# A change to a kernel

A Trainium2 kernel in Tile. Each change is traced through the code before it is run; then its result is given, and at the end why.

## The inputs

From the reference program:

~~~python
D_MODEL = 1024
BATCH = 1
SEQ = 512
DEPTH = 2
MIX_WIDTH = 2 * D_MODEL
HEAD_DIM = 64
BLOCK = 128
SWA_HEADS = (MIX_WIDTH // 4) // HEAD_DIM
SWA_KV_HEADS = SWA_HEADS // 4
SWA_WINDOW = 128
FOX_HEADS = (MIX_WIDTH // 4) // HEAD_DIM
SSM_HEAD_DIM = 64
SSM_HEADS = (MIX_WIDTH // 2) // SSM_HEAD_DIM
SSM_GROUPS = 2
SSM_STATE = 128
SSM_CONV = 4
SSM_CHUNK = 128
MEM_TOKENS = 256
MEM_HEADS = 4
MEM_HEAD_DIM = D_MODEL // MEM_HEADS
ROPE_THETA = 10000.0
EPS = 1e-6
NEG_INF = -1e30
SWA_W = SWA_HEADS * HEAD_DIM
SWA_KV_W = SWA_KV_HEADS * HEAD_DIM
FOX_W = FOX_HEADS * HEAD_DIM
SSM_W = SSM_HEADS * SSM_HEAD_DIM
SSM_BC_W = SSM_GROUPS * SSM_STATE
SSM_CONV_W = SSM_W + 2 * SSM_BC_W
IN_SPLITS = (SWA_W, SWA_KV_W, SWA_KV_W, SWA_W,
             FOX_W, FOX_W, FOX_W, FOX_HEADS, FOX_W,
             SSM_W, SSM_CONV_W, SSM_HEADS)
IN_W = SWA_W + 2 * SWA_KV_W + SWA_W + 4 * FOX_W + FOX_HEADS + SSM_W + SSM_CONV_W + SSM_HEADS
GRID_W = 64
CTX_LEN = 256
NA_HEADS = 6
def setup_inputs(seed=0):
    out = dict(first_inputs(seed))
    for name, value in second_inputs(seed + 1).items():
        if name != "x":
            out[name + "_2"] = value
    return out
def setup_inputs(seed=0):
    import zlib
    import numpy as np
    out = dict(_drawn_inputs(seed))
    spreads = {}
    factors = {'swa_sinks': 8.0,
     'ssm_norm_w': 2.934,
     'norm_xq_w': 8.0,
     'norm_mem_w': 8.0,
     'ctx_2': 2.879,
     'na_q_norm_2': 8.0,
     'na_k_norm_2': 8.0,
     'na_rpb_2': 6.704,
     'hg_norm_2': 2.961}
    for name, (base, spread) in spreads.items():
        noise = np.random.default_rng([zlib.crc32(name.encode()), seed]).standard_normal(out[name].shape)
        drawn = base * np.exp(spread * noise) if base else spread * noise
        out[name] = jnp.asarray(drawn.astype(out[name].dtype))
    for name, factor in factors.items():
        out[name] = (out[name] * factor).astype(out[name].dtype)
    return out
~~~

## The kernel

This version passes the check below. Parts that the changes do not touch are left out, as marked.

~~~python
import math
from contextlib import ExitStack, contextmanager
import numpy as np
import concourse.bass as bass
import concourse.tile as tile
from concourse import mybir
F32 = mybir.dt.float32
F32R = mybir.dt.float32r
BF = mybir.dt.bfloat16
I32 = mybir.dt.int32
U32 = mybir.dt.uint32
U8 = mybir.dt.uint8
AF = mybir.ActivationFunctionType
OP = mybir.AluOpType
AX = mybir.AxisListType
PSUM = bass.MemoryType.PSUM
P = 128
D = 1024
T = 512
KT = D // P
DEPTH = 2
NEG = -1.0e30
BIG = 1.0e37
EPS = 1e-6
O_QA, O_KA, O_VA, O_GA = 0, 512, 640, 768
O_QB, O_KB, O_VB, O_FB, O_GB = 1280, 1792, 2304, 2816, 2824
O_Z, O_XBC, O_DT = 3336, 4360, 5896
PAIR = [h for j in range(4) for h in (j, 4 + j)]
def _pieces(w, nf=1):
    k, n = w.shape
    c = nf * P
    return np.ascontiguousarray(w.reshape(k // P, P, n // c, c).transpose(2, 1, 0, 3).reshape(n // c, P, -1))
def _cols(v):
    return np.ascontiguousarray(v.reshape(-1, P).T)
def _bc(v):
    return np.ascontiguousarray(np.broadcast_to(v.reshape(1, -1), (P, v.size)))
def _heads(base, order, hd=64):
    return np.concatenate([np.arange(base + h * hd, base + (h + 1) * hd) for h in order])
def _const1():
# ... lines 40 to 54 left out
    c["sgn"] = np.tile(np.concatenate([-np.ones(8), np.ones(16)]).astype(f)[None], (P, 1))
# ... lines 56 to 60 left out
    rope = np.concatenate([np.tile(cos, (4, 1)), np.tile(np.concatenate([-sin, sin], 0), (2, 1))], 1)
    return c, b, np.ascontiguousarray(rope)
def _pack(c):
    off, o = {}, 0
    for k, v in c.items():
        off[k] = (o, v.shape[1])
        o += v.shape[1]
    return np.ascontiguousarray(np.concatenate(list(c.values()), 1)), off
def _layout(inp):
    g = {k: np.asarray(v) for k, v in inp.items()}
    A = {}
# ... lines 72 to 118 left out
NACOL = np.arange(64)
NA_WS = np.clip(NACOL - 8, 0, 48)
NA_KS = [0, 8, 24, 32]
LV = (1, 2, 4, 8, 16)
NAORD = np.concatenate([np.arange(16), np.arange(32, 48), np.arange(16, 32), np.arange(48, 64)])
# ... lines 124 to 147 left out
def _rpb(r):
    ci, ri = np.arange(P) // 8, np.arange(P) % 8
    u, rk = np.arange(48), np.arange(8)
    dr = rk[None, None, :] - ri[:, None, None] + 7
    dc = np.clip(u[None, :, None] - 16 - ci[:, None, None] + 15, 0, 30)
    return np.ascontiguousarray(r[:, dr, dc].transpose(1, 0, 2, 3).reshape(P, 6 * 384))
def _layout2(g, A, vec, cst):
# ... lines 155 to 162 left out
    for l in range(DEPTH):
# ... lines 164 to 175 left out
        wr = np.concatenate([g["w_router_2"][l], np.zeros((D, 16), w.dtype)], 1)
        A[f"wr{l}"] = np.ascontiguousarray(wr.reshape(KT, P, 32).transpose(1, 0, 2).reshape(P, -1))
        for nm, key in (("eg", "w_exp_gate_2"), ("eu", "w_exp_up_2")):
            A[f"{nm}{l}"] = np.ascontiguousarray(
# ... lines 180 to 185 left out
        for nm, key in (("q", "na_q_norm_2"), ("k", "na_k_norm_2")):
            vec[f"w{nm}{l}"] = np.ascontiguousarray(np.tile(g[key][l][NAORD], 2)[:, None])
        vec[f"hgn{l}"] = np.ascontiguousarray(np.tile(g["hg_norm_2"][l], 2)[:, None])
        vec[f"cw2{l}"] = np.ascontiguousarray(
            g["conv_w_2"][l].reshape(3, 2, P).transpose(2, 1, 0).reshape(P, 6))
EW = 11
FILL_NA = (0, 1) * 6
FILL_H = (1, (0, 1, 0, 1, 0, 1, 0), 1, 0)
def feat(x):
    return [x[:, k] for k in range(KT)]
class _K:
    def __init__(self, ctx, tc, A, off, boff):
        self.tc, self.nc, self.A = tc, tc.nc, A
        self.n = self.ns = 0
        self.off, self.boff = off, boff
        self.packs = {}
        self.queue, self.early = [], []
        self.side, self.due = iter(()), 0
        e = ctx.enter_context
        self.pools = {"one": e(tc.tile_pool(name="p_one", bufs=1)),
                      "y": e(tc.tile_pool(name="p_y", bufs=8, reuse_waits="tile"))}
        self.ps = e(tc.tile_pool(name="ps", bufs=1, space=PSUM))
        self.ps_bufs = {"g": 2, "s": 2, "t": 2, "o": 1, "a": 1}
    @contextmanager
    def scope(self, **bufs):
        self.ns += 1
        with ExitStack() as st:
            for nm, n in bufs.items():
                self.pools[nm] = st.enter_context(self.tc.tile_pool(name=f"p{self.ns}_{nm}", bufs=n, reuse_waits="tile"))
            yield
        for nm in bufs:
            del self.pools[nm]
    def nm(self, base="t"):
        self.n += 1
        return f"{base}_{self.n}"
    def tl(self, tag, shape, dt=F32):
        return self.pools[tag].tile(shape, dt, name=self.nm(tag), tag=tag)
    def one(self, name, shape, dt=F32):
        return self.pools["one"].tile(shape, dt, name=name, tag=name)
    def sm(self, name, shape, dt=F32):
        return self.pools["sm"].tile(shape, dt, name=self.nm(name), tag=name)
    def s1(self, name, shape, dt=F32):
        return self.pools["s1"].tile(shape, dt, name=self.nm(name), tag=name)
    def pt(self, tag, shape=None, dt=F32):
        return self.ps.tile(shape or [P, 512], dt, name=self.nm("ps" + tag), tag=tag, bufs=self.ps_bufs[tag])
    def pack(self, pool, *names):
        for n in names:
            t = self.pools[pool].tile([P, self.A[n].shape[1]], F32, name=n + "_sb", tag=n)
            self.nc.sync.dma_start(t, self.A[n])
            self.packs[n] = t
    def c(self, k):
        n, o, w = self.off[k]
        return self.packs[n][:, o:o + w]
    v = c
    def consts(self):
        nc = self.nc
        self.pack("one", "const2", "vec2")
        self.idf = self.c("id")
        self.onesf = self.one("onesf", [P, P])
        nc.vector.memset(self.onesf, 1.0)
    def consts1(self):
        self.pack("s1", "const1", "vec1")
        w = self.A["constb"].shape[1]
        cb = self.s1("cstb", [P, w], BF)
        self.nc.gpsimd.dma_start(cb, self.A["constb"])
        self.band0b, self.bandb, self.causb, self.idb, selb = (cb[:, o:o + n] for o, n in self.boff.values())
        self.selb = selb[:72]
    def rsqrt(self, ss, n, scale, out=None):
        a = self.s1("rq_a", [P, 36])[:, :n]
        self.nc.vector.tensor_scalar(a, ss, scale, EPS, OP.mult, OP.add)
        return self.newton(a, n, out)
# ... lines 257 to 291 left out
    def to_feat(self, src, nt, dst, tag, ss=None):
        nc = self.nc
        xs = [[self.tl(tag, [P, 512]) for _ in range(2)] for _ in range(nt)]
        for s in range(2):
            for i in range(nt):
                nc.sync.dma_start(xs[i][s], src[i * P:(i + 1) * P, s * 512:(s + 1) * 512])
                if ss is not None:
                    j = self.tl("tg", [P, 512])
                    nc.scalar.activation(j, xs[i][s], AF.Square, accum_out=ss[:, s * nt + i:s * nt + i + 1])
        for k in range(KT):
            ps = self.pt("t")[:, :nt * P]
            for i in range(nt):
# ... lines 304 to 311 left out
        def push(k=None):
            nonlocal acc, wait
            if k is None and tag == "ac":
                return acc, wait
            if wait is not None and wait is not acc:
                self.nc.vector.tensor_tensor(acc, acc, wait, OP.add)
            if k is None:
                return (acc,)
            sq = self.tl(tag if acc is None else "t", [P, 512])[:, :nt * P]
            acc = sq if acc is None else acc
            self.nc.scalar.activation(sq, x[k], AF.Square, scale=1.0 if w is None else w[:, k:k + 1])
            wait = sq
        return push
    def all_sums(self, x, nt, tag="ac"):
        push = self.sums(x, nt, None, tag)
        for k in range(KT):
            push(k)
        return push()
    def over_features(self, pq, *sums):
        cols = [[c[:, i:i + P] for c in s] for s in sums for i in range(0, s[0].shape[-1], P)]
        mm = [(n, c[j]) for j in range(2) for n, c in enumerate(cols) if j < len(c)]
        for i, (n, c) in enumerate(mm):
            self.nc.tensor.matmul(pq[:, n:n + 1], c, self.onesf[:, :1], start=i == 0, stop=i == len(mm) - 1)
        return len(cols)
    def fold(self, *sums):
        pq = self.pt("t")
        n = self.over_features(pq, *sums)
        return self.rsqrt(pq[:, :n], n, 1.0 / D)
    def row_of(self, rs, nt, tag="t"):
        pb = self.pt("t")[:, :nt * P]
        for i in range(nt):
            self.nc.tensor.transpose(pb[:, i * P:(i + 1) * P], rs[:, i:i + 1].to_broadcast([P, P]), self.idf)
        rb = self.tl(tag, [P, 512])[:, :nt * P]
        self.nc.scalar.activation(rb, pb, AF.Copy)
        return rb
    def pair(self, tag, w):
        if w <= 256:
            hl = self.tl(tag, [P, 2, 256], F32R)
            return hl[:, 0, :w], hl[:, 1, :w]
        return self.tl(tag, [P, 512], F32R)[:, :w], self.tl(tag, [P, 512], F32R)[:, :w]
    def norm(self, x, nt, wcol, bcol=None, tag="h", keep=None, rb=None, ps=None):
        out = []
        for _ in self.norm_steps(out, x, nt, wcol, bcol, tag, keep, rb, ps):
            pass
        return out
    def norm_steps(self, out, x, nt, wcol, bcol=None, tag="h", keep=None, rb=None, ps=None):
        nc = self.nc
        if rb is None:
            rb = self.row_of(self.fold(self.all_sums(feat(x), nt) if ps is None else ps), nt)
            yield
        for k in range(KT):
            t = self.tl("t", [P, 512])[:, :nt * P]
            nc.vector.scalar_tensor_tensor(t, x[:, k], wcol[:, k:k + 1], rb, OP.mult, OP.mult)
# ... lines 365 to 376 left out
    def load(self, src):
        nc = self.nc
        w = src.shape[-1]
        raw = self.tl("wr", [P, 1024])[:, :w]
        nc.sync.dma_start(raw, src)
        hi = self.tl("wh", [P, 1024], F32R)[:, :w]
        nc.scalar.activation(hi, raw, AF.Copy)
        lo = self.tl("wl", [P, 1024], F32R)[:, :w]
        nc.vector.tensor_tensor(lo, raw, hi, OP.subtract)
        return hi, lo
    def ahead(self, src, *tiles):
        self.early += [self.load(src[p]) for p in tiles]
    def mm3(self, ps, a, b, first, last):
        t = self.nc.tensor
        t.matmul(ps, a[0], b[0], start=first, stop=False)
        t.matmul(ps, a[0], b[1], start=False, stop=False)
        t.matmul(ps, a[1], b[0], start=False, stop=last)
    def gemm(self, *args):
        for _ in self.steps(*args):
            pass
    def later(self, *args):
        g = self.steps(*args)
        self.queue.append(g)
        return g
    def fill(self, n=1):
        while n and self.queue:
            if next(self.queue[0], None) is None:
                self.queue.pop(0)
            else:
                n -= 1
    def aside(self):
        self.due += 1
        if self.due % 2 == 0:
            for _ in range(2):
                next(self.side, None)
    def until(self, g):
        while g in self.queue:
            self.fill()
    def steps(self, src, tiles, sets, cb, nf=1, first=0):
        kk = len(sets[0])
        tiles = list(tiles)
        order = [[(p, s)] for p in tiles[first:] for s in reversed(range(len(sets)))] if first else \
            [[(p, s)] for p in tiles for s in range(len(sets))]
        if first:
            order = [[(p, s)] for s in range(1, len(sets)) for p in tiles[:first]] + \
                [[(p, 0) for p in tiles[:first]]] + order
        w = {}
        for group in order:
# ... lines 425 to 428 left out
            for f in range(nf):
# ... lines 430 to 435 left out
                for (p, s), ps in zip(group, out):
                    cb(p * nf + f, s, ps)
            if group[-1][1] == (0 if first else len(sets) - 1):
                self.aside()
                yield True
    def gate(self, ps, out):
        t = self.tl("tg", [P, 512])[:, :ps.shape[-1]]
        self.nc.scalar.activation(t, ps, AF.Tanh, scale=0.5)
        self.nc.vector.scalar_tensor_tensor(out, t, 1.0, ps, OP.add, OP.mult)
    def hilo(self, src, tag):
        hi, lo = self.pair(tag, src.shape[-1])
        self.nc.scalar.activation(hi, src, AF.Copy)
        self.nc.vector.tensor_tensor(lo, src, hi, OP.subtract)
        return hi, lo
    def tokens(self, src, nt, dst):
        pp = self.pt("t")[:, :nt * P]
        for i in range(nt):
            self.nc.tensor.transpose(pp[:, i * P:(i + 1) * P], src[:, i * P:(i + 1) * P], self.idf)
        self.nc.scalar.activation(dst, pp.rearrange("p (i d) -> p i d", i=nt), AF.Copy)
    def add_to(self, x, *sums):
        def cb(f, s, ps):
            self.nc.vector.tensor_tensor(x[:, f], x[:, f], ps, OP.add)
            for push in sums:
                push(f)
        return cb
    def mixer1(self, l, x, ps, rb):
        nc = self.nc
        A = self.A
# ... lines 464 to 469 left out
        def small(k, t):
            rows4.append((k, t))
            if len(rows4) == 4:
                for k, t in rows4:
                    ten.matmul(pz[32 * (k % 4):32 * (k % 4) + 32], ws[:, k], t, start=k < 4, stop=k >= 4)
                rows4.clear()
        self.ahead(wf, 0, 1)
        hT = self.norm(x, 4, self.v(f"nmix{l}"), keep=small, rb=rb, ps=ps)
        V = []
        def cb_v(f, s, ps):
            t = self.tl("tg", [P, 512])
            act.activation(t, ps, AF.Copy)
            o = self.tl("f2", [P, 4, P])
            self.tokens(t, 4, o)
            V.append(o)
# ... lines 485 to 489 left out
        def cb_rope(f, s, ps):
            sw = self.tl("tg", [P, 512])
            for b in range(4):
                act.activation(sw[b * 32:(b + 1) * 32], ps[(b ^ 1) * 32:(b ^ 1) * 32 + 32], AF.Copy)
            o = self.tl("f2", [P, 512])
            vec.tensor_tensor(o, ps, rope, OP.mult)
            pool.tensor_tensor(sw, sw, rops, OP.mult)
            vec.tensor_tensor(o, o, sw, OP.add)
            qk.append(o)
        def cb_gate(lst):
            def cb(f, s, ps):
                o = self.tl("f2", [P, 512])
                self.gate(ps, o)
                lst.append(o)
            return cb
# ... lines 505 to 537 left out
        vec.tensor_scalar(nacs, cm[:, :, 8:], -1.0, None, OP.mult)
        parts = self.s1("parts", [P, 4, 72], BF)
        r = self.s1("res24", [P, 4, 24])
        vec.tensor_copy(parts[:, :, :24], cm)
        vec.tensor_tensor(r, cm, parts[:, :, :24], OP.subtract)
        vec.tensor_copy(parts[:, :, 24:48], r)
        vec.tensor_tensor(r, r, parts[:, :, 24:48], OP.subtract)
        vec.tensor_copy(parts[:, :, 48:], r)
        pr = self.pt("t", [P, 512], BF)
        for i in range(4):
            ten.transpose(pr[:72, i * P:(i + 1) * P], parts[:, i], self.idb)
        rows = self.s1("rows", [72, 512], BF)
        vec.tensor_copy(rows, pr[:72])
# ... lines 551 to 564 left out
                    for i2 in range(2):
                        i = 2 * ip + i2
                        k0 = max(i - 1, 0) * P
                        n = 256 if i else P
                        ten.matmul(s3[:, i2, 256 - n:], qT[j][a * 64:a * 64 + 64, i * P:(i + 1) * P],
                                   kT[a * 64:a * 64 + 64, k0:k0 + n], start=False, stop=i2 == 1)
                    m = self.sm("mx", [P, 2])
                    vec.tensor_reduce(m, s3, AX.X, OP.max)
                    nmx = self.sm("nmx", [P, 2])
                    vec.tensor_scalar(nmx, m, -0.125, nsink[:, hh:hh + 1], OP.mult, OP.min)
                    p3 = self.tl("t", [P, 2, 256])
                    den = self.sm("den", [P, 4])
                    for i2 in range(2):
                        act.activation(p3[:, i2], s3[:, i2], AF.Exp, bias=nmx[:, i2:i2 + 1], scale=0.125,
                                       accum_out=den[:, i2:i2 + 1])
                    act.activation(den[:, 2:4], nmx, AF.Exp, bias=self.v(f"sink{l}")[:, hh:hh + 1])
                    vec.tensor_tensor(den[:, :2], den[:, :2], den[:, 2:4], OP.add)
                    rd = self.sm("rd", [P, 2])
                    vec.reciprocal(rd, den[:, :2])
                    for i2 in range(2):
                        vec.tensor_scalar(p3[:, i2], p3[:, i2], rd[:, i2:i2 + 1], None, OP.mult)
                    p2.append(p3)
                for i2 in range(2):
                    i = 2 * ip + i2
                    self.weigh(po[:, i * P:(i + 1) * P], [p[:, i2] for p in p2],
                               [(b * P, va[:, i - 1 + b]) for b in range(0 if i else 1, 2)])
            y = self.tl("t", [P, 512])
            self.gemm(wf, [10 + j], [hT], cb_gate(ga))
            vec.scalar_tensor_tensor(y, po, 0.5, ga[j], OP.mult, OP.mult)
            y0.append(self.hilo(y, "y"))
        self.side = self.adaln(l)
        kq = []
        def cb_keep(f, s, ps):
            o = self.tl("f2", [P, 512])
            act.activation(o, ps, AF.Copy)
            kq.append(o)
        for j in range(4):
            self.gemm(wf, [14 + j, 18 + j], [hT], cb_keep)
        gb, y1 = [], []
        self.gemm(wf, range(22, 26), [hT], cb_gate(gb))
        self.gemm(A[f"w_o{l}0"], range(4), [y0], self.add_to(x), 2)
        for j in range(4):
            po = self.pt("o")
            for i in range(4):
                n = (i + 1) * P
                ss = []
                for a in range(2):
                    h = 2 * j + a
                    s_ = self.pt("s")[:, :n]
                    ten.matmul(s_, self.selb[:, h:h + 1].to_broadcast([72, P]), rows[:, :n], start=True, stop=False)
                    ten.matmul(s_[:, i * P:], self.idb, self.causb, start=False, stop=False)
                    ten.matmul(s_, kq[2 * j + 1][a * 64:a * 64 + 64, i * P:(i + 1) * P],
                               kq[2 * j][a * 64:a * 64 + 64, :n], start=False, stop=True)
                    ss.append(s_)
                pr_ = self.softmax_rows(ss, n, 0.125)
                self.weigh(po[:, i * P:(i + 1) * P], pr_, [(kt * P, vb[j][:, kt]) for kt in range(i + 1)])
            y = self.tl("t", [P, 512])
            vec.scalar_tensor_tensor(y, po, 0.5, gb[j], OP.mult, OP.mult)
            y1.append(self.hilo(y, "y"))
        cv = self.s1("cvh", [P, 12, 5])
        vec.tensor_scalar(cv, self.v(f"conv{l}").rearrange("p (f j) -> p f j", f=12), 0.5, None, OP.mult)
        bc, xg = [], []
        def cb_conv(f, s, ps):
            k = f - 26
# ... lines 629 to 638 left out
            vec.scalar_tensor_tensor(o, th, 1.0, a_, OP.add, OP.mult)
            (bc if k < 4 else xg).append(o)
        self.gemm(wf, range(26, 38), [hT], cb_conv)
        zg = []
        ys = []
        for g in range(2):
# ... lines 645 to 648 left out
            for c in range(4):
                pp = self.pt("t")
                for ft in range(4):
                    ten.transpose(pp[:, ft * P:(ft + 1) * P], xg[4 * g + ft][:, c * P:(c + 1) * P], self.idf)
                o = self.tl("f2", [P, 8, 64])
                vec.tensor_tensor(o, pp.rearrange("p (h d) -> p h d", h=8),
# ... lines 655 to 657 left out
            for c in range(4):
# ... lines 659 to 692 left out
                for ft in range(4):
                    f = 4 * g + ft
                    xv = xg[f][:, cs]
                    vec.scalar_tensor_tensor(xv, xv, self.v(f"dsk{l}")[:, f:f + 1], py[:, ft], OP.mult, OP.add)
                if c < 3:
# ... lines 698 to 714 left out
        for f in range(8):
            vec.scalar_tensor_tensor(zg[f], zg[f], 0.5, xg[f], OP.mult, OP.mult)
            push(f)
            w = self.v(f"nssm{l}")[:, f:f + 1]
# ... lines 719 to 723 left out
        def cb_y(f, s, ps):
            t = self.tl("tg", [P, 512])
            vec.tensor_tensor(t, ps, rb, OP.mult)
            pool.tensor_tensor(x[:, f], x[:, f], t, OP.add)
            push(f)
# ... lines 729 to 748 left out
    def memory_in(self, l, mem):
        ten, vec, act = self.nc.tensor, self.nc.vector, self.nc.scalar
        mT = []
        for k in range(KT):
            ps = self.pt("t")[:, :256]
            for i in range(2):
# ... lines 755 to 761 left out
    def memory_kv(self, l, mT, between):
        A = self.A
        act = self.nc.scalar
        kT, vm = [], []
        def cbk(f, s, ps):
            if f % 2 == 0:
                kT.append(self.tl("f2", [P, 512]))
            act.activation(kT[-1][:, (f % 2) * 256:(f % 2) * 256 + 256], ps, AF.Copy)
        def cbv(f, s, ps):
            if f % 2 == 0:
                vm.append(self.tl("f2", [P, 2, 2, P]))
            t = self.tl("tg", [P, 512])[:, :256]
            act.activation(t, ps, AF.Copy)
            self.tokens(t, 2, vm[-1][:, f % 2])
        for n, cb in (("k", cbk), ("v", cbv)):
            for _ in self.steps(A[f"w_m{n}{l}"], range(8), [mT], cb):
                next(between, None)
        return kT, vm
    def memory1(self, l, x, mT, ps, cx):
        nc = self.nc
        A = self.A
# ... lines 783 to 786 left out
        def cbq(f, s, ps):
            o = self.tl("f2", [P, 512])
            act.activation(o, ps, AF.Copy)
            qT.append(o)
# ... lines 791 to 820 left out
    def final_norm(self, ps):
        nc = self.nc
        pq = self.pt("t")[:, :8]
        self.over_features(pq, *ps)
        rr = self.one("rfin", [P, 2, 4])
        a = self.s1("rq_a", [P, 36])[:, :8]
        m = self.s1("rq_m", [P, 8])
        nc.vector.tensor_scalar(m, pq, 1.0 / D, None, OP.mult)
        nc.vector.tensor_scalar(a[:, :4], m[:, :4], EPS, None, OP.add)
        nc.vector.scalar_tensor_tensor(a[:, 4:], a[:, :4], EPS, m[:, 4:], OP.mult, OP.add)
        self.newton(a, 8, rr.rearrange("p v i -> p (v i)"))
        return rr
    def softmax_rows(self, ss, n, scale):
        vec = self.nc.vector
        w = len(ss)
        m = self.sm("mx", [P, 2])
        for a, s_ in enumerate(ss):
# ... lines 838 to 849 left out
    def weigh(self, po, ps, blocks):
        ten = self.nc.tensor
        for b0 in range(0, len(blocks), 2):
            bl = blocks[b0:b0 + 2]
            pp = self.pt("t")
# ... lines 855 to 857 left out
            pT = self.tl("t", [P, 512])
            w = 2 * len(bl) * P
            self.nc.scalar.activation(pT[:, :w], pp[:, :w], AF.Copy)
            for i, (_, v) in enumerate(bl):
                for a in range(2):
                    ten.matmul(po[a * 64:a * 64 + 64], v[:, a * 64:a * 64 + 64],
                               pT[:, (2 * i + a) * P:(2 * i + a + 1) * P],
                               start=b0 + i == 0, stop=b0 + i == len(blocks) - 1)
    def consts2(self):
        nc, A = self.nc, self.A
        self.hm = self.one("hm", [P, 5 * 32], U8)
        hm = self.tl("t", [P, 512])[:, :5 * 32]
        nc.sync.dma_start(hm, A["hmask"])
        nc.vector.tensor_copy(self.hm, hm)
        cc = self.v("cc").rearrange("p (k v) -> p k v", v=2)
        th = self.sm("cth", [P, 8, 2])
        nc.scalar.activation(th, cc, AF.Tanh, scale=0.5)
        hc = self.sm("chf", [P, 8, 2])
        nc.vector.tensor_scalar(hc, cc, 0.5, None, OP.mult)
        self.cs = self.one("cs", [P, 8, 32])
        nc.vector.memset(self.cs, 0.0)
        nc.vector.scalar_tensor_tensor(self.cs[:, :, :2], th, 1.0, hc, OP.add, OP.mult)
        lbl = self.v("lbl")
        self.lb = self.one("lb", [P, 2, 6])
        nc.vector.tensor_tensor(self.lb[:, 0], lbl[:, :6], lbl[:, 6:], OP.subtract)
        nc.vector.tensor_tensor(self.lb[:, 1], lbl[:, 6:], lbl[:, :6], OP.subtract)
        nc.scalar.activation(self.lb, self.lb, AF.Exp)
        nc.vector.tensor_scalar(self.lb, self.lb, BIG, 1.0, OP.min, OP.add)
        nc.vector.reciprocal(self.lb, self.lb)
        self.mod = [self.one(f"mod{l}", [P, 6, 8, 2]) for l in range(DEPTH)]
    def adaln(self, l):
        nc = self.nc
        bm = self.v(f"bm{l}")
        for s in range(3):
            ps = self.pt("a")
            for n in range(16):
                hf, k = n // 8, n % 8
                raw = self.tl("wm", [P, 1024])
                nc.sync.dma_start(raw, self.A[f"wm{l}"][s * 16 + n])
                for j in range(4):
                    nc.tensor.matmul(ps[32 * j:32 * j + 32, hf * 256:hf * 256 + 256], self.cs[:, k],
                                     raw[:, j * 256:(j + 1) * 256], start=k == 0, stop=k == 7)
                yield
            row = self.tl("t", [P, 512])
            nc.scalar.activation(row, ps, AF.Copy)
            pq = self.pt("a")
            for b in range(4):
                nc.tensor.transpose(pq[:, b * P:(b + 1) * P], row[:, b * P:(b + 1) * P], self.idf)
            nc.vector.tensor_tensor(
                self.mod[l][:, 2 * s:2 * s + 2].rearrange("p m (h b) v -> p (m h) b v", h=2),
                pq.rearrange("p (b j r) -> p j b r", b=4, j=4)[:, :, :, :2],
                bm[:, 16 * s:16 * s + 16].rearrange("p (j b) -> p j b", j=4)[:, :, :, None].to_broadcast([P, 4, 4, 2]),
                OP.add)
    def mod_cols(self, l, v, n, w):
        a = self.sm("mA", [P, 8])
        b = self.sm("mB", [P, 8])
        m = self.mod[l]
        self.nc.vector.scalar_tensor_tensor(a, m[:, n + 1, :, v], 1.0, w, OP.add, OP.mult)
        self.nc.vector.tensor_copy(b, m[:, n, :, v])
        return a, b
    def add_gated(self, l, n, x, cx, *sums):
        def cb(f, s, ps):
            dst = (x if s == 0 else cx)[:, f]
            self.nc.vector.scalar_tensor_tensor(dst, ps, self.mod[l][:, n, f, s:s + 1], dst, OP.mult, OP.add)
            if sums:
                sums[s](f)
        return cb
    def mixer2(self, l, x, cx, need, rows, prev):
# ... lines 926 to 942 left out
        both = [hT, hcT]
        mine = both if need else [hT]
        seg = [slice(0, 512), slice(512, 768)]
        bycol = lambda a: a.rearrange("p (c r) -> p r c", r=8)
        byrow = lambda a: a.rearrange("p (r c) -> p r c", r=8)
        V = []
# ... lines 949 to 966 left out
        if rows is not None:
            rw = self.row_of(rows[:, 0], 4)
            for k in range(KT):
                vec.scalar_tensor_tensor(x[:, k], x[:, k], w[:, k:k + 1], rw, OP.mult, OP.mult)
        cos = self.tl("f3", [P, 512])
# ... lines 972 to 980 left out
        for nm, f0 in (("k", 3), ("q", 6)):
            sets = both if nm == "k" else mine
            raws = []
            pss = self.pt("o")
            def cb(f, s, ps, f0=f0, raws=raws, pss=pss, ns=len(sets)):
                if s == 0:
                    raws.append(self.tl("e3", [P, 768]))
                n = 4 if s == 0 else 2
                act.activation(raws[-1][:, seg[s]], ps, AF.Copy)
                sq = self.tl("tg", [P, 512])[:, :n * P]
                act.activation(sq, raws[-1][:, seg[s]], AF.Square)
                for i in range(n):
                    c = (f - f0) * 12 + s * 8 + 2 * i
                    ten.matmul(pss[:, c:c + 2], sq[:, i * P:(i + 1) * P], self.c("ind2"),
                               start=f == f0 and s == 0 and i == 0, stop=f == f0 + 2 and s == ns - 1 and i == n - 1)
            self.gemm(vf, range(f0, f0 + 3), sets, cb)
            nb = 6 if len(sets) == 2 else 4
            ss = self.sm("ssn", [P, 36])
            s3 = ss[:, :6 * nb].rearrange("p (f c) -> p f c", f=3)
# ... lines 1000 to 1002 left out
            for f in range(3):
# ... lines 1004 to 1007 left out
                o = self.tl("f3", [P, 768])
                for s in range(len(sets)):
                    i0, n = (0, 4) if s == 0 else (4, 2)
                    pb = self.pt("t")[:, :n * P]
# ... lines 1012 to 1024 left out
        I, got = [], []
        def cbi(f, s, ps):
            if s == 0:
                I.append(self.tl("v", [P, 9, P]))
            n = 4 if s == 0 else 2
            t = self.tl("tg", [P, 512])[:, :n * P]
            act.activation(t, ps, AF.Copy)
            self.tokens(t, n, I[-1][:, 4 * s:4 * s + n])
        def hgrn_in(ft):
            self.hgrn_in(ft, vf, both, mine, got)
            return self.later(vf, [21 + ft], both, cbi)
        ready = [hgrn_in(0)]
        mix = []
        for hp in range(3):
            po = self.pt("o")
            G = self.tl("n", [P, 2, 384])
# ... lines 1041 to 1075 left out
            mix.append((hi, lo))
            if need:
                po = self.pt("o")[:, :256]
                for i in range(2):
# ... lines 1080 to 1089 left out
        W = 768 if need else 512
# ... lines 1091 to 1093 left out
        def cbu(f, s, ps):
            if s == 0:
                uu[f - 24] = self.tl("e3", [P, 768])
            act.activation(uu[f - 24][:, seg[s]], ps, AF.Copy)
        def cbc(f, s, ps):
            k = f - 26
            w = ps.shape[-1]
            if s == 0:
                yy[k] = self.tl("e3", [P, 768])
            z = self.tl("xc", [P, 514])
            pool.memset(z[:, 0:w + 2:w + 1], 0.0)
            vec.tensor_tensor(z[:, 1:w + 1], ps, uu[k][:, seg[s]], OP.mult)
            d = yy[k][:, seg[s]]
            vec.tensor_scalar(d, z[:, 0:w], cw[:, k, 0:1], None, OP.mult)
            for j in (1, 2):
                vec.scalar_tensor_tensor(d, z[:, j:j + w], cw[:, k, j:j + 1], d, OP.mult, OP.add)
        def cbb(f, s, ps):
            d = yy[f - 28][:, seg[s]]
            vec.tensor_tensor(d, ps, d, OP.mult)
        def out_part(n, parts, *sums):
            sets = [[self.hilo(o[:, :512], "h") for o in parts]]
            if need:
                sets.append([self.hilo(o[:, 512:], "y") for o in parts])
            self.gemm(A[f"v_o{l}{n}"], range(4), sets, self.add_gated(l, 2, x, cx, *sums), 2)
        sets = [[(a[:, sg], b[:, sg]) for a, b in mix] for sg in (seg if need else seg[:1])]
        self.until(ready[0])
        self.gemm(A[f"v_o{l}0"], range(4), sets, self.add_gated(l, 2, x, cx), 2)
        for ft in range(3):
# ... lines 1122 to 1124 left out
            else:
                for k in range(2):
                    self.later(vf, [24 + k], mine, cbu)
                    self.later(vf, [26 + k], mine, cbc)
                    self.later(vf, [28 + k], mine, cbb)
            self.hgrn(l, ft, got[ft], I[ft], need, om)
        self.fill(99)
        out_part(1, [yy[0], yy[1]])
        push = [self.router(l, 0, x, 4, "a")] + ([self.router(l, 1, cx, 2, "o")] if need else [])
        out_part(2, om, *push)
        return [p() for p in push]
# ... lines 1136 to 1157 left out
    def hgrn(self, l, ft, got, I, need, om):
        nc = self.nc
        ten, vec, act, pool = nc.tensor, nc.vector, nc.scalar, nc.gpsimd
        W = 768
        SW = 768 if need else 512
        ntl = SW // P
        q, K = got[0], got[1]
        F = self.tl("z2", [P, 2, 768])
        Q = self.tl("z2", [P, 2, 768])
# ... lines 1167 to 1188 left out
        S = self.tl("n", [P, 768])[:, :64 * ntl].rearrange("p (a i t) -> p a i t", a=2, t=32)
# ... lines 1190 to 1192 left out
        def view(t, off, *dims):
            a = t[:]
            return bass.AP(tensor=a.tensor, offset=a.offset + off, ap=[list(a.ap[0])] + [list(d) for d in dims])
        def level(n, lhs, rhs):
            ps = [self.pt("s")[:, :ntl * n].rearrange("p (i t) -> p i t", t=n) for _ in range(2)]
            for i in range(ntl):
                for a in range(2):
                    for g in range(P // n):
                        t0 = i * P + g * n
                        ten.matmul(ps[a][g * n:(g + 1) * n, i], lhs(a, g, t0), rhs(a, g, t0), start=True, stop=True)
            return ps
        def merge(m):
            k_, q_ = view(K, 0, *dims(m, W)), view(Q, 0, *dims(m, SW))
            vec.tensor_tensor(k_, k_, view(F, m, (2 * m, W // (2 * m)), (768 - m, 2), (0, m)), OP.mult)
            vec.tensor_tensor(q_, q_, view(F, 768 + m, (2 * m, SW // (2 * m)), (-768 - m, 2), (0, m)), OP.mult)
            fd = ((768, 2), (2 * m, W // (2 * m)))
            vec.tensor_tensor(view(F, 0, *fd), view(F, 0, *fd), view(F, m, *fd), OP.mult)
# ... lines 1210 to 1258 left out
        for i0, i1 in ((0, 4), (4, 6)):
# ... lines 1260 to 1269 left out
            for n, (a, i, x, y) in enumerate(mm):
                ten.matmul(po[half(a), (i - i0) * P:(i - i0 + 1) * P], x, y, start=n < 2, stop=n >= len(mm) - 2)
            act.activation(osum[:, i0 * P:i1 * P], po[:, :(i1 - i0) * P], AF.Copy)
        sq = self.tl("f3", [P, 768])
# ... lines 1274 to 1295 left out
    def router(self, l, v, x, nt, tag):
# ... lines 1297 to 1301 left out
        pb = self.pt("t")[:, :16]
        for k in range(KT):
            ten.matmul(pb, b2[:, k:k + 1].to_broadcast([P, P]), wr[:, k, :16], start=k == 0, stop=k == KT - 1)
        vec.tensor_copy(y[:, 256:272], pb)
        vec.tensor_tensor(wr, wr, a2[:, :, None].to_broadcast([P, 8, 32]), OP.mult)
# ... lines 1307 to 1309 left out
        def push(k=None):
            if k is not None:
                squares(k)
                wait.append(k)
            if k is None or len(wait) == 6:
                for j in wait[:4]:
                    ten.matmul(pl[32 * (j % 4):32 * (j % 4) + 32], wr[:, j], x[:, j], start=j < 4, stop=j >= 4)
                del wait[:4]
            return None if k is not None else (squares(), pl, y)
        return push
    def route(self, l, v, x, nt, cap, state, got):
        nc = self.nc
        ten, vec, act = nc.tensor, nc.vector, nc.scalar
        W = nt * P
# ... lines 1324 to 1350 left out
        for i in range(nt):
            raw, row = self.tl("in", [P, D]), self.tl("row", [P, D])
            for s in range(2):
                pq = self.pt("s")
                for k in range(4):
                    ten.transpose(pq[:, k * P:(k + 1) * P], x[:, 4 * s + k, i * P:(i + 1) * P], self.idf)
                act.activation(row[:, s * 512:(s + 1) * 512], pq, AF.Copy, scale=rs[:, i:i + 1])
                act.activation(raw[:, s * 512:(s + 1) * 512], pq, AF.Copy)
            nc.gpsimd.dma_start(self.normed[v][i * P:(i + 1) * P, :], row)
            nc.gpsimd.dma_start(self.acc[v][i * P:(i + 1) * P, :], raw)
        val = self.s1(f"val{v}", [16, cap])
        idx = self.s1(f"idx{v}", [16, cap], U32)
# ... lines 1363 to 1391 left out
            pq = self.pt("t")
            for k in range(4):
                ten.transpose(pq[:, k * P:(k + 1) * P],
                              self.mod[l][:, 5, 4 * s + k, v:v + 1].to_broadcast([P, P]), self.idf)
            act.activation(gate[:, s * 512:(s + 1) * 512], pq, AF.Copy)
        got[v] = gi, si, vw, gate
    def ffn(self, l, x, cx, need, states):
        nc, A = self.nc, self.A
        ten, vec, act = nc.tensor, nc.vector, nc.scalar
        acts = [("gu", 0)] + [a for q in range(1, 8) for a in (("gu", q), ("d", q - 1))] + [("d", 7)]
        pieces = []
        for what, q in acts:
            ee = (2 * q, 2 * q + 1)
            if what == "gu":
                pieces += [A[f"{n}{l}"][2 * e + j] for j in range(2) for n in ("eg", "eu") for e in ee]
            else:
                pieces += [A[f"ed{l}"][2 * e + j] for j in range(2) for e in ee]
        spare = [x[:, :4], x[:, 4:], cx.rearrange("p (k h) c -> p k (h c)", h=2)]
        loaded = []
        def fetch():
            n = len(loaded) % (EW + len(spare))
            raw = self.tl("ew", [P, 4, 512]) if n < EW else spare[n - EW]
            nc.sync.dma_start(raw, pieces[len(loaded)].rearrange("p (k c) -> p k c", k=4))
            loaded.append(raw)
        nxt = [0]
        def eload():
            if nxt[0] == len(loaded):
                fetch()
            nxt[0] += 1
            return loaded[nxt[0] - 1]
        for _ in range(EW):
            fetch()
        streams = [(0, x, 4, 64)] + ([(1, cx, 2, 32)] if need else [])
        got = {}
        run = [self.route(l, v, xs, nt, cap, states[v], got) for v, xs, nt, cap in streams]
        for _ in range(6):
            for r in run:
                next(r, None)
        self.experts(l, acts, got, eload)
        if need:
            self.reload(x, cx)
    def gather(self, v, gi, n):
        row = self.tl("in", [P, D])
        self.nc.gpsimd.indirect_dma_start(row[:], None, self.normed[v][:, :],
                                          bass.IndirectOffsetOnAxis(ap=gi[:, n:n + 1], axis=0))
        return row
    def modulated(self, v, row):
        nc = self.nc
        o = self.tl("xg", [P, KT, P])
        a2, b2 = self.mods[v]
        for s in range(2):
            pq = self.pt("t")
            for k in range(4):
                nc.tensor.transpose(pq[:, k * P:(k + 1) * P], row[:, (4 * s + k) * P:(4 * s + k + 1) * P], self.idf)
            for k in range(4):
                d = 4 * s + k
                nc.scalar.activation(o[:, d], pq[:, k * P:(k + 1) * P], AF.Identity, scale=a2[:, d:d + 1], bias=b2[:, d:d + 1])
        return o
    def experts(self, l, acts, got, eload):
        nc = self.nc
        ten, vec, act, pool = nc.tensor, nc.vector, nc.scalar, nc.gpsimd
        self.mods = {v: self.mod_cols(l, v, 3, self.v(f"n2{l}")) for v in got}
        two = 1 in got
        rows, xg, hid = {}, {}, {}
        def fetch(q):
            for v in range(1 + (two and q % 2 == 0)):
                if q < 8:
                    rows[v, q] = self.gather(v, got[v][0], q // 2 if v else q)
        def inputs(q):
            for v in range(1 + (two and q % 2 == 0)):
                if q < 8:
                    xg[v, q] = xg[v, q + v] = self.modulated(v, rows.pop((v, q)))
        def hidden(q, v, g, u, n):
            th = self.tl("t", [P, 512])[:n]
            act.activation(th, g, AF.Tanh, scale=0.5)
            vec.scalar_tensor_tensor(th, th, 1.0, g, OP.add, OP.mult)
            if v:
                uu = self.tl("t", [P, 512])[:n]
                act.activation(uu, u, AF.Copy)
# ... lines 1471 to 1478 left out
        def gate_up(q):
            pg, pu = self.pt("g"), self.pt("g")
            pv = self.pt("o") if two else None
            x0 = xg[0, q]
            for j in range(2):
                w = [[eload() for _ in range(2)] for _ in range(2)]
                if two:
                    for k in range(4):
                        d = 4 * j + k
                        for n in range(2):
                            for e in range(2):
                                r = (2 * n + e) * 32
                                c = (2 * (q % 2) + e) * 32
                                ten.matmul(pv[r:r + 32], xg[1, q][:, d, c:c + 32], w[n][e][:, k],
                                           start=d == 0, stop=d == 7)
                    if j:
# ... lines 1495 to 1502 left out
        def down(q):
# ... lines 1504 to 1529 left out
            self.scatter(0, y, si, q, 64)
        fetch(0)
        fetch(1)
        inputs(0)
        for what, q in acts:
            if what == "gu":
                fetch(q + 2)
                inputs(q + 1)
                gate_up(q)
            else:
                down(q)
    def scatter(self, v, y, si, q, n):
        for e in range(2):
            self.nc.gpsimd.indirect_dma_start(
                self.acc[v][:, :], bass.IndirectOffsetOnAxis(ap=si[:, 2 * q + e:2 * q + e + 1], axis=0),
                y[e * n:(e + 1) * n, :], None, compute_op=OP.add)
    def reload(self, x, cx):
        nc = self.nc
        ss = self.s1("ssr", [P, 6])
        for v, xs, nt, c0 in ((1, cx, 2, 0), (0, x, 4, 2)):
            for i in range(nt):
                row = self.tl("in", [P, D])
                nc.scalar.dma_start(row, self.acc[v][i * P:(i + 1) * P, :])
                j = self.tl("row", [P, D])
                nc.scalar.activation(j, row, AF.Square, accum_out=ss[:, c0 + i:c0 + i + 1])
                for s in range(2):
                    pq = self.pt("t")
                    for k in range(4):
                        nc.tensor.transpose(pq[:, k * P:(k + 1) * P], row[:, (4 * s + k) * P:(4 * s + k + 1) * P], self.idf)
                    d = xs[:, 4 * s:4 * s + 4, i * P:(i + 1) * P]
                    nc.vector.tensor_copy(d, pq.rearrange("p (k c) -> p k c", k=4))
            c = slice(c0, c0 + nt)
            self.rsqrt(ss[:, c], nt, 1.0 / D, self.rs2[:, c])
    def block2(self, x, cx, rb, dram, out):
        self.rs2 = self.one("rs2", [P, 6])
        for l in range(DEPTH):
            need = l < DEPTH - 1
            with self.scope(v=3, z2=4, n=1, e3=5, sb=1, f3=9, h=16, t=5, tg=2, xc=1, wr=2, wh=2, wl=2, sm=2, s1=1):
                states = self.mixer2(l, x, cx, need, *rb)
            self.normed = [dram.tile([n, D], F32, name=f"normed{l}{n}", tag=f"n{n}") for n in ((T, 256) if need else (T,))]
            self.acc = [dram.tile([n, D], F32, name=f"acc{l}{n}", tag=f"a{n}") for n in (T, 256)] if need else [out]
            with self.scope(ew=EW, row=4, **{"in": 4}, xg=4, hid0=2, **({"hid1": 2} if need else {}), t=5, sm=2, s1=1):
                self.ffn(l, x, cx, need, states)
            rb = None, self.rs2
def tile_body(ctx, tc, A, off, boff, out):
    nc = tc.nc
    K = _K(ctx, tc, A, off, boff)
    dram = ctx.enter_context(tc.tile_pool(name="p_dram", bufs=1, space=bass.MemoryType.DRAM))
    K.consts()
    x = K.one("x", [P, KT, T])
    cx = K.one("cx", [P, KT, 256])
    with K.scope(wr=2, wh=3, wl=3, t=6, tg=3, h=16, f2=24, ac=2, xc=2, wm=2, sm=2, s1=1):
        ss = K.s1("ssx", [P, 8])
        K.to_feat(A["x"], 4, x, "f2", ss)
# ... lines 1584 to 1587 left out
        ps = None
        for l in range(DEPTH):
# ... lines 1590 to 1593 left out
            (ps, *pw), hcT = K.memory1(l, x, mT, ps, cx)
            for _ in K.side:
                pass
        rb = K.final_norm([ps, *pw]), hcT
    K.block2(x, cx, rb, dram, out)
def kernel(**inputs):
# ... lines 1600 to 1604 left out
    for name, a in layout.items():
        a = np.ascontiguousarray(a)
        arrays[f"in_{name}_dram"] = a
        aps[name] = nc.dram_tensor(f"in_{name}_dram", a.shape, mybir.dt.from_np(a.dtype), kind="ExternalInput").ap()
    out = nc.dram_tensor("out_0_dram", (T, D), F32, kind="ExternalOutput").ap()
# ... lines 1610 to 1615 left out
~~~

## The check

Each version is built for the chip and then run in the instruction-level simulator with its race detector on. The run must end, and the outputs must be finite and agree with the reference within bounds. A version can fail by a data race, a semaphore race, a deadlock, NaN or inf, wrong values, a read of memory that it has not written, or a refusal by the build. The simulator fills memory that was never written with NaN and refuses most reads of bytes that still belong to an earlier tile. Tile gives a tile its slot at its first write; tiles of one tag take their slots in the order in which the code first writes them, while other ready work may be reordered; a deadlock over slots is found when the kernel is built. The race detector takes semaphore waits and drains, with what follows from them, as order. Queue order serves between TensorE's matmuls and transposes, except in the row-tile case below; on another engine it does not order a compute instruction's write after an earlier compute instruction's read, whatever the distance. It also counts as data races, when nothing orders them, two engines on one PSUM bank and 32-partition quadrant, reads included; two matmuls from different row tiles of one tiling mode into one bank and quadrant; and two Pool instructions in which different Q7 cores both read or both write the same 16 partitions, the cores being counted from each operand's start partition. A wait on an engine's compute instruction covers its earlier compute instructions. Most reads of SBUF or PSUM bytes last written under another tensor's name are refused, padding included.

## Change 1, to the kernel above

~~~diff
--- before.py
+++ after.py
@@ -592,7 +592,7 @@
             self.gemm(wf, [10 + j], [hT], cb_gate(ga))
             vec.scalar_tensor_tensor(y, po, 0.5, ga[j], OP.mult, OP.mult)
             y0.append(self.hilo(y, "y"))
-        self.side = self.adaln(l)
+        self.side = self.adaln(l, range(3 if l == 0 else 1))
         kq = []
         def cb_keep(f, s, ps):
             o = self.tl("f2", [P, 512])
@@ -885,14 +885,14 @@
         nc.vector.tensor_scalar(self.lb, self.lb, BIG, 1.0, OP.min, OP.add)
         nc.vector.reciprocal(self.lb, self.lb)
         self.mod = [self.one(f"mod{l}", [P, 6, 8, 2]) for l in range(DEPTH)]
-    def adaln(self, l):
+    def adaln(self, l, parts, tag="wm"):
         nc = self.nc
         bm = self.v(f"bm{l}")
-        for s in range(3):
+        for s in parts:
             ps = self.pt("a")
             for n in range(16):
                 hf, k = n // 8, n % 8
-                raw = self.tl("wm", [P, 1024])
+                raw = self.tl(tag, [P, 1024])
                 nc.sync.dma_start(raw, self.A[f"wm{l}"][s * 16 + n])
                 for j in range(4):
                     nc.tensor.matmul(ps[32 * j:32 * j + 32, hf * 256:hf * 256 + 256], self.cs[:, k],
@@ -1419,15 +1419,26 @@
                 fetch()
             nxt[0] += 1
             return loaded[nxt[0] - 1]
-        for _ in range(EW):
+        for _ in range(4):
             fetch()
         streams = [(0, x, 4, 64)] + ([(1, cx, 2, 32)] if need else [])
         got = {}
         run = [self.route(l, v, xs, nt, cap, states[v], got) for v, xs, nt, cap in streams]
-        for _ in range(6):
+        ada = [self.adaln(l + 1, (n,), "xg") if need else iter(()) for n in (2, 1)]
+        for n in range(6):
             for r in run:
                 next(r, None)
+            for _ in range((0, 3, 3, 4, 4, 3)[n]):
+                if len(loaded) < EW:
+                    fetch()
+                next(ada[0], None)
+        for _ in ada[0]:
+            pass
+        while len(loaded) < EW:
+            fetch()
         self.experts(l, acts, got, eload)
+        for _ in ada[1]:
+            pass
         if need:
             self.reload(x, cx)
     def gather(self, v, gi, n):
@@ -1437,7 +1448,7 @@
         return row
     def modulated(self, v, row):
         nc = self.nc
-        o = self.tl("xg", [P, KT, P])
+        o = self.tl("xg", [P, D]).rearrange("p (k c) -> p k c", k=KT)
         a2, b2 = self.mods[v]
         for s in range(2):
             pq = self.pt("t")
~~~

### Trace

1. Hunks in order.
- mixer1: `self.side = self.adaln(l, range(3 if l == 0 else 1))`. Layer 0 keeps parts 0, 1, 2; layer 1 keeps only part 0.
- `adaln(self, l, parts, tag="wm")`: loops over `parts`; the raw weight tile [P, 1024] F32 takes `tag`. PSUM tag `a` (1 buffer), SBUF tag `t` and `self.mod[l]` are used as before.
- ffn: 4 `ew` fetches first, the other 7 spread over the route loop; part 2 of layer l+1 steps with tag `xg` between route steps; part 1 follows `experts`; both only when `need`.
- modulated: tile `xg` becomes [P, D], viewed as [P, 8, 128].

2. Which parts of `mod[1]` are read, and when? Part s writes `self.mod[l][:, 2 * s:2 * s + 2]`: part 0 fills rows 0–1, part 1 rows 2–3, part 2 rows 4–5. Layer 1's rows are wanted by `mixer2(1, ...)`: `add_gated(l, 2, ...)` reads row 2, and a `mod_cols` with n=3 reads rows 3 and 4. The route code reads row 5 of its own layer. In `block2`, `self.ffn(0, ...)` with `need` true comes before `mixer2(1)`. Inside it part 2 is drained by `for _ in ada[0]: pass`, and part 1 by `for _ in ada[1]: pass`. All six rows are traced before the first printed layer-1 reader of rows 2–5, and Tile records the read-after-write on `mod1`.

3. Is part 0 of layer 1 complete in time? `K.side` is drained by `for _ in K.side: pass` after `memory1` in the layer loop. With one part the generator ends sooner; `aside` uses `next(self.side, None)`, which tolerates exhaustion. Rows 0–1 stand before block2. Layer 0 gets all three parts as before.

4. Does ffn of layer 0 read `mod[1]` while it is being filled? `experts` calls `mod_cols(l, v, 3, ...)` with l=0, and the printed route line reads `self.mod[l][:, 5, ...]`, again l=0. `mod0` and `mod1` are separate tiles (`self.one(f"mod{l}", ...)`). No overlap.

5. Count the interleaving. The counts (0, 3, 3, 4, 4, 3) sum to 17. `adaln` with one part yields 16 times (n=0..15); the 17th `next` runs the row copy, the transposes and the add, then ends.
- Trip 0: both routes step, no adaln.
- Trip 1: three weights, n=0..2.
- Trip 3: after 3+3, n=6..9, crossing from hf=0 to hf=1 at n=8.
- Trip 5: n=14, n=15, then the tail.

Fetches: 4, then one per inner turn while `len(loaded) < EW`: 7 by trip 1, 10 by trip 2, 11 in trip 3, after which the guard stops. For layer 1, `ada` holds empty iterators and the same 11 are reached. All eleven have n < EW, so `spare` (x, cx) is not used early, while route still reads x.

6. Is the accumulation in bank `a` disturbed at the hf change? At n=8, k=0, `start=True` into columns 256–511 of quadrants j=0..3 clears the bits of the whole bank there. The first half is by then finished (k=7 at n=7), and the Trainium skill's PSUM page states that bits are cleared, not data. The first half therefore survives, and no later matmul adds to it. Matmuls of route between these go to other tiles, hence to other banks. The four matmuls use K=128 on a single row tile and differ only in column quadrant, so the row-tile rule is not touched.

7. Does bank `a` still hold the router's logits? `self.router(l, 0, x, 4, "a")` names that tag, and `pl` travels in `states` to route. The reading lines are left out. Were they in a later step, the first matmul into adaln's `ps` would simply wait for the release of `pl`, because `ps_bufs["a"]` is 1 and Tile orders the reuse. Could that wait close a cycle? A cycle needs route to depend on adaln. Route reads x, `states` and layer 0's `mod`; adaln feeds only `mod1`. The shared resources are slots: `a`, `t` and `xg`. No printed route line takes `a` or `xg`.

8. Within adaln, `ps` and then `pq` share the single `a` slot. `act.activation(row, ps, AF.Copy)` is the last reader of `ps` and precedes the first transpose into `pq`. So `pq` can be given the slot with nothing later needed.

9. The `xg` slots: 4. Raw n=0..3 take the four, n=4 needs the four matmuls of n=0, which need only `self.cs` and the `a` bank. n=15 reuses the slot of n=11. Then `inputs(0)` in `experts` takes the next ones, after the last raws are consumed by TensorE. The order of first writes is code order: 16 raws, then expert tiles, then 16 raws of part 1. Each predecessor's readers are traced earlier: `gate_up(7)` comes before `ada[1]` is run. The sync queue holding a raw DMA delays only later weight loads, which nothing in adaln waits for in reverse.

10. The view in `modulated`: `self.tl("xg", [P, D]).rearrange("p (k c) -> p k c", k=KT)` gives [128, 8, 128] contiguous; 8*128 = 1024. `o[:, d]` and the reader `xg[1, q][:, d, c:c + 32]` index it unchanged. Rearranging a tile directly is done on `rr` and `cx` too. Both users of the tag are 4096 B per partition, so the pool of 4 does not grow.

11. Who wrote the operands? `self.cs` comes from `one`, written in `consts2`, alive throughout; `self.idf` is from `const2`, also in `one`. `bm1` comes through `self.v`. Its packing line is left out; were it in `vec1`, the tile would belong to the first scope's `s1`. The printed `_layout2` fills one `vec` with the second block's vectors (`wq`, `hgn`), and adaln serves that block; `vec2` is packed in `one`. No printed line contradicts this. Raw is fully written by a DMA of `wm1[s * 16 + n]`, with s=2 covering 32–47 and s=1 covering 16–31 of the same 48 pieces.

12. SBUF `t`: `row` is one of five slots, written by ScalarE on the 17th step and read by four transposes. Its release hangs only on `pq`'s slot, shown free in step 8. The vector add reads one PSUM operand, `pq`, with `bm` from SBUF, which the PSUM page allows.

13. Part 1 after `experts` writes neither x nor cx, so `reload` keeps its own dependences. Its `ps` waits for any user of `a` in the unseen `down`, in code order, and no reader of that user comes later than adaln.

14. Weighing: the counts, rows and slots agree, and the arithmetic is the same as before, only later. The riskiest new access is the matmul into `a` between route steps, closed by the single-buffer tag together with adaln's independence of route. The residual doubt is in route's unseen tags and the packing of `bm1`. The forecast is that the version passes.

Verdict before the run: it passes the check (chance of passing: 88 in 100).

### Result

The version passed the check. It also gave the right result on a Trainium2 chip.

## Why change 1 passed

A near version deadlocked:

~~~text
DeadlockException: Deadlock detected!
Tile psa_3837_18785 (needed by I-18786, InstMatmult from kernel.py::1521) is waiting for a slot of tag 'a' of pool 'ps' (bufs=1); all of that tag's slots are held by psa_3784_18454.
Tile hid1_3858_18940 (needed by I-18941, InstActivation from kernel.py::1486) is waiting for a slot of tag 'hid1' of pool 'p3_hid1' (bufs=2); all of that tag's slots are held by hid1_3810_18608, hid1_3829_18748.
Tile pss_3869_19004 (needed by I-19005, InstMatmult from kernel.py::1535) is waiting for a slot of tag 's' of pool 'ps' (bufs=2); all of that tag's slots are held by pss_3840_18812, pss_3841_18822.
[cut]
~~~

From that version to this one:

~~~diff
--- before.py
+++ after.py
@@ -1425,5 +1425,5 @@
         got = {}
         run = [self.route(l, v, xs, nt, cap, states[v], got) for v, xs, nt, cap in streams]
-        ada = self.adaln(l + 1, (2, 1), "xg") if need else iter(())
+        ada = [self.adaln(l + 1, (n,), "xg") if need else iter(()) for n in (2, 1)]
         for n in range(6):
             for r in run:
@@ -1432,9 +1432,11 @@
                 if len(loaded) < EW:
                     fetch()
-                next(ada, None)
+                next(ada[0], None)
+        for _ in ada[0]:
+            pass
         while len(loaded) < EW:
             fetch()
         self.experts(l, acts, got, eload)
-        for _ in ada:
+        for _ in ada[1]:
             pass
         if need:
~~~

It could most easily have broken at the single `a` slot of PSUM (`"a": 1`). `ada = [self.adaln(l + 1, (n,), "xg") if need else iter(()) for n in (2, 1)]` keeps it right; `for _ in ada[0]: pass` then finds that generator already ended. The loop makes 0+3+3+4+4+3 = 17 `next` calls. A one-part generator yields 16 times; the 17th call runs the row copy, transposes and add, then ends. Nothing of part 1 is open during `experts`.

In the near version one generator held `(2, 1)`. Its 17th call finished part 2, went on to part 1, took a new `self.pt("a")` and issued its first four matmuls. The other 15 weights were traced after `self.experts(...)`. The message fits: psa_3837, needed by I-18786, an InstMatmult, waits for tag `a`, held by psa_3784, very likely part 1's accumulator. By the line shift of the diffs, that matmul falls in the left-out lines of `down`. Part 1's later `xg` tiles come after all the expert tiles in code order, so neither side could go on; the hid1 and pss waits are likely downstream.

The rule, from the code and the stated slot order: a slot stays held until its last reader, and one tag's tiles are first written in code order.

The trace in hindsight. Step 5 decided it: the 17th `next` "runs the row copy, the transposes and the add, then ends". Step 9 adds that gate_up(7) precedes part 1, and step 13 places part 1's tile after `down`'s users of `a`. Step 7 looked for a cycle between adaln and route only; an accumulator left open across `experts`, the near version's failure, was not asked about. Steps 7, 11 and 13 rested on left-out lines: route's tags, the packing of `bm1`, and the users of `a` in `down`. The pass settles those for this version, and the right result on the chip agrees.

To carry over. When a generator that accumulates in a one-buffer PSUM tag is stepped between other work, count its yields against the `next` calls, and check that no call opens the next accumulator before code that also takes that tag.
